# A change to a kernel

A Trainium2 kernel in raw Bass. Each change is traced through the code before it is run; then its result is given, and at the end why.

## The inputs

From the reference program:

~~~python
D_MODEL = 1024
BATCH = 1
SEQ = 512
DEPTH = 1
N_HEADS = 16
HEAD_DIM = D_MODEL // N_HEADS
N_MIXERS = 2
CHUNK = 64
LEFT_CHUNKS = 8
BAND = (LEFT_CHUNKS + 1) * CHUNK
REL_CLIP = 128
N_REL = (CHUNK - 1) + REL_CLIP + 1
Q_BLOCK = 128
D_FF = int(math.ceil(D_MODEL * 8 / 3 / 256) * 256)
N_A_LAYERS = (DEPTH + N_MIXERS - 1) // N_MIXERS
RMS_EPS = 1e-6
N_BRANCH = 4
BRANCH_WIDTH = 512
EPS = 1e-6
GM_GROUPS = 4
GM_CHUNK = 128
GM_GROUP_DIM = BRANCH_WIDTH // GM_GROUPS
DSA_HEADS = 4
DSA_HEAD_DIM = BRANCH_WIDTH // DSA_HEADS
DSA_LATENT = 128
IDX_HEADS = 4
IDX_DIM = 64
TOPK_MAX = 256
CONV_WIDTH = 3
FOX_HEADS = 4
FOX_HEAD_DIM = BRANCH_WIDTH // FOX_HEADS
W = BRANCH_WIDTH
IN_SPLITS = (
    W, W, W,
    W, DSA_LATENT, IDX_HEADS * IDX_DIM, IDX_DIM, IDX_HEADS, W,
    W, W, W, W,
    W, W, W, FOX_HEADS, W,
    N_BRANCH * D_MODEL,
)
IN_WIDTH = sum(IN_SPLITS)
_drawn_inputs = setup_inputs
def setup_inputs(seed=0):
    out = dict(first_inputs(seed))
    for name, value in second_inputs(seed + 1).items():
        if name != "x":
            out[name + "_2"] = value
    return out
def setup_inputs(seed=0):
    import zlib
    import numpy as np
    out = dict(_drawn_inputs(seed))
    spreads = {}
    factors = {'g_post_mix': 3.314,
     'g_pre_ffn': 3.199,
     'g_post_ffn': 4.819,
     'norm_g_2': 4.023,
     'gm_ln_g_2': 28.183,
     'gm_ln_b_2': 64.0,
     'gm_b_s_2': 6.193,
     'dsa_kv_g_2': 22.882,
     'dsa_w_uk_2': 4.159,
     'fox_b_f_2': 50.424}
    for name, (base, spread) in spreads.items():
        noise = np.random.default_rng([zlib.crc32(name.encode()), seed]).standard_normal(out[name].shape)
        drawn = base * np.exp(spread * noise) if base else spread * noise
        out[name] = __import__('jax').numpy.asarray(drawn.astype(out[name].dtype))
    for name, factor in factors.items():
        out[name] = (out[name] * factor).astype(out[name].dtype)
    return out
~~~

## The kernel

This version passes the check below. Parts that the changes do not touch are left out, as marked.

~~~python
from contextlib import ExitStack
import numpy as np
import concourse.bass as bass
from concourse import mybir
F32 = mybir.dt.float32
F32R = mybir.dt.float32r
ACT = mybir.ActivationFunctionType
ALU = mybir.AluOpType
AX_X = mybir.AxisListType.X
P = 128
S = 512
TT = S // P
D = 1024
KD = D // P
# ... lines 15 to 19 left out
FC = FF // P
PLAIN, UP_QUADS = 2, 5
HALF_FC = FC // 2
DOWN_CHUNKS = ((0, 4), (4, 8), (8, HALF_FC))
N_DOWN = len(DOWN_CHUNKS)
ST = S // 2
W = 512
KW = W // P
# ... lines 28 to 35 left out
BLK = 2048
RING = 2
PARTS = 4
PLAIN_22, CHAIN_1, CHAIN_2 = 2, 3, 4
AHEAD_SLOT, AHEAD_RAW = 3, 5
# ... lines 41 to 54 left out
PRODUCTS = 7
# ... lines 56 to 59 left out
X, V, Z, Y = range(4)
COLUMN_BANK = (X, Z, V, X, X, X, Z)
# ... lines 62 to 65 left out
G_11, G_12, G_SUM_2, G_SUM_1, G_PAIR, G_SUM_4, G_22 = range(PRODUCTS)
GATE_BANK = (X, V, X, V, X, V, X)
GATE_OPENS = (G_11, G_12, G_SUM_1)
N_BESIDE = 2
QLAT_AT = ((0, 1, 0), (0, 1, 2), (1, 0, 1), (1, 0, 3))
ROW_PARTS = ("11", "12", "22", "21")
ROW_OPERANDS = ("11", "21", "sum1", "22", "sum2", "pair", "sum4")
ROW_LEFT = ("a11", "a12", "s1", "s4", "s2", "s3", "a22")
ROW_BANK = (X, V, Z, Z, X, X, X)
GROUPS = [f"down{b}" for b in range(N_DOWN)] + [f"quad{f}" for f in range(len(GATE_QUADS))] + ["out"]
OUT_OPERANDS = ("21", "sum4", "11", "sum1", "sum2", "pair", "22")
OUT_LEFT = {"a12": (0, 0), "a22": (0, ST), "a11": (KW, 0), "s1": (KW, ST), "s2": (0, 0), "s3": (0, ST), "s4": (KW, 0)}
OUT_BANK = (Z, Y, X, V, X, X, V)
OUT_AHEAD, OUT_RING = (0, 1, 3), (2, 4, 5, 6)
OUT_TILES = (2, 3, 0, 1)
AHEAD_AT = (3, 5)
# ... lines 82 to 91 stand in the diff
           9: [("s3", 0)], 10: [("s3", 1)], 11: [("s3", 2)]}
DOWN_ORDER = [(b, r) for b in range(N_DOWN) for r in range(2)]
DOWN_LAST = [(0, 0), (0, 1), (1, 0), (2, 0), (1, 1), (2, 1)]
def plan():
    first, use, done, n, e, open_blocks = {}, {}, [], 0, 0, 0
    def add(name, blocks, uses):
        nonlocal n, e, open_blocks
        first[name], use[name] = n, e
# ... lines 100 to 136 left out
    for half in range(2):
# ... lines 138 to 142 left out
        for half in range(2 if f >= 2 else 0):
# ... lines 144 to 150 left out
def places():
    slot, loads, at, summed, blocks, ordinary, count = {}, {}, {}, {}, 0, 0, [0] * 5
# ... lines 153 to 197 left out
        g, part = GROUPS.index("out"), OUT_OPERANDS[j]
        if part in SUMS:
# ... lines 200 to 202 left out
    split_at, last = {}, {}
# ... lines 204 to 208 left out
        last[b] = max((o for o in range(b) if split_at[o] == split_at[b]), default=None)
    return slot, loads, at, summed, blocks, split_at, last
SLOT, LOADS, STREAM_AT, SUMMED, N_BLOCKS, SPLIT_AT, BEFORE = places()
# ... lines 212 to 215 left out
U_DSA = U_FOX + BH * TT
N_UNITS = len(UNITS)
# ... lines 218 to 224 left out
NCOL = {n: i for i, n in enumerate(NORMS)}
# ... lines 226 to 239 left out
SCOL = {n: i for i, n in enumerate(SQUARES)}
def build(nc, dram, out):
    ctx = ExitStack()
    with ctx:
        def sb(name, shape, dt=F32):
            return ctx.enter_context(nc.sbuf_tensor(name, shape, dt))
        def sem(name):
            return ctx.enter_context(nc.semaphore(name))
        w_ring = [sb(f"w_raw{i}", [P, BLK]) for i in range(RING)]
        w_hi = [sb(f"w_hi{i}", [P, BLK], F32R) for i in range(RING)]
        w_lo = [sb(f"w_lo{i}", [P, BLK], F32R) for i in range(RING)]
        with nc.sbuf_tensor("xT_f32", [P, 2, KD, S], F32) as xT_f32:
# ... lines 252 to 256 left out
        g_post = sb("g_post", [P, D])
        with nc.sbuf_tensor("act_f32", [P, 2, 3 * KW, S], F32) as act_f32, nc.sbuf_tensor("arena_r", [P, 13576], F32R) as arena_r:
# ... lines 259 to 305 left out
        w_hi, w_lo = [*w_hi, act_hi[:, 6:6 + KW, :].rearrange("p c s -> p (c s)")], [*w_lo, arena_r[:, 2048:2048 + BLK]]
# ... lines 307 to 320 left out
        left_hi, left_lo = ([part[:, 0:6, :].rearrange("p c (x s) -> p (c x) s", s=ST) for part in parts]
                            for parts in ((act_hi, xT_hi), (act_lo, xT_lo)))
# ... lines 323 to 365 left out
        out_x = xT_f32[:, 0, :, :].rearrange("p c s -> p (c s)").rearrange("p (t d) -> p t d", d=D)
        out_m = [view(12040, D), view(8192, D), view(2048, D), view(3072, D)]
        out_junk = view(8192 + D, W)
        bank = [ctx.enter_context(nc.psum_tensor(f"bank{i}", [P, S], F32)) for i in range(4)]
        sc = [ctx.enter_context(nc.psum_tensor(f"sc{i}", [P, S], F32)) for i in range(2)]
# ... lines 371 to 373 left out
        up_bank = [[bank[0], bank[1]], [bank[2], bank[3]], [sc[0], sc[1]]]
# ... lines 375 to 386 left out
        first_rounded, first_rest = sem("first_rounded"), sem("first_rest")
        w_rounded, w_split, w_used = sem("w_rounded"), sem("w_split"), sem("w_used")
# ... lines 389 to 393 left out
        x2_spilled, x2_loaded, aconst_loaded, out_stored = sem("x2_spilled"), sem("x2_loaded"), sem("aconst_loaded"), sem("out_stored")
# ... lines 395 to 400 left out
        xpose_done, xT_rounded, xT_split = sem("xpose_done"), sem("xT_rounded"), sem("xT_split")
# ... lines 402 to 412 left out
        up_full, up_copied, up_added, up_silu, hidden_done = (sem(n) for n in ("up_full", "up_copied", "up_added", "up_silu", "hidden_done"))
# ... lines 414 to 416 left out
        quad_full = sem("quad_full")
# ... lines 418 to 426 left out
        merged_rounded, merged_split = sem("merged_rounded"), sem("merged_split")
        ahead_loaded = [sem(f"ahead_loaded{i}") for i in range(len(OUT_AHEAD))]
        ahead_rounded, ahead_split = sem("ahead_rounded"), sem("ahead_split")
        pool_gained = sem("pool_gained")
        out_left, out_full, out_added = sem("out_left"), sem("out_full"), sem("out_added")
# ... lines 432 to 434 left out
        out_gained, out_a_ready, out_b_ready = sem("out_gained"), sem("out_a_ready"), sem("out_b_ready")
        def freed(e):
            return bank_free[e % 4], e // 4 + 1
        def block_done(eng, b):
            what, count = DONE[b]
            eng.wait_ge({"w_used": w_used, "bank_full": bank_full, "quad_full": quad_full, "up_full": up_full, "down_full": down_full,
                         "out_full": out_full}[what], count)
        def quad_done(eng, f, i, h):
            eng.wait_ge(quad_full, 2 * (PRODUCTS * f + i) + h + 1)
        def bank_half(place):
            return place[:, :].rearrange("p (m s) -> p m s", s=ST)
        def quarter(f, first, tok):
            return [(sig_piece if f else bz_piece)[first // 2 + h][:, :, ST * tok:ST * tok + ST] for h in range(2)]
        def sigmoids(f):
            return 6 * f - 4
        def columns_of(b):
            if FIRST["up0"] <= b < FIRST["a_v"]:
                chunks = KW
                if b >= FIRST["down"]:
                    lo, hi = DOWN_CHUNKS[(b - FIRST["down"]) % N_DOWN]
                    chunks = hi - lo
                return [slice(0, 2 * W), slice(2 * W, W * chunks)]
# ... lines 457 to 464 stand in the diff
        def left_count(name, p):
            return KW + 2 * (list(OUT_LEFT).index(name) - 2) + p + 1
        def last_add(t, half):
            return max(n for n, (_, _, *place) in enumerate(OUT_ADDS) if place == [t, half]) + 1
        def step(steps, n):
            for _ in range(n):
                next(steps, None)
# ... lines 472 to 476 left out
        def part_columns(i):
            return slice(BLK // PARTS * i, BLK // PARTS * (i + 1))
        stream = dram["weights"]
        out_rows = out.rearrange("(t p) d -> p t d", p=P)
        pre_use = {"pre0": 0, "pre1": 1, "pre2": 2}
        def half_at(name, t, j):
            return FIRST_HALVES.index((t, j)) if name == "pre0" else 2 * (TT * pre_use[name] + t) + j
# ... lines 484 to 492 left out
        O_DSA = O_FOX + BH
        block = ctx.enter_context(nc.Block())
        @block.sync
        def _(sp):
            def load(b):
                where = SLOT[b]
                before = [o for o in range(b) if SLOT[o] == where]
                if before:
                    sp.wait_ge(w_split, PARTS * (before[-1] + 1))
# ... lines 502 to 508 left out
            def load_chain(q):
                b = FIRST[f"up{q}"]
                where = SLOT[b, "21"]
# ... lines 512 to 519 left out
            out_tok = out_rows
# ... lines 521 to 587 left out
            sp.dma_start(g_post[:, :], dram["final_g"].partition_broadcast(P)).then_inc(gpost_loaded, 16)
# ... lines 589 to 606 left out
            load_ahead(1)
            loads(quad + 3, FIRST["out"] + 1)
            sp.wait_ge(quad_full, 2 * PRODUCTS * len(QUADS))
            load_ahead(2)
# ... lines 611 to 620 stand in the diff
            nc.gpsimd.memset(ident[:, :], 0.0).then_inc(ident_made, 1)
            nc.gpsimd.memset(cmask[:, :], 0.0).then_inc(masks_made, 1)
            pool.wait_ge(ident_made, 1)
            nc.gpsimd.affine_select(out=ident[:, :], in_=ident[:, :], compare_op=ALU.not_equal, fill=1.0, base=0,
# ... lines 625 to 628 left out
            for place in biases:
                nc.gpsimd.memset(place[0:CHUNK, BIAS_W - CHUNK:BIAS_W], NEG).then_inc(corner_masked, 1)
# ... lines 631 to 635 left out
            def root(name, t):
                n = NCOL[name, t]
                pool.wait_ge(var_done, n + 1)
                nc.gpsimd.tensor_tensor(rstd[:, n:n + 1], var[:, n:n + 1], minus_half[:, :], ALU.pow).then_inc(rstd_done, 1)
# ... lines 640 to 644 left out
            nc.gpsimd.tensor_copy(w_hi[0][:, second], w_raw[0][:, second]).then_inc(second_rounded, 1)
            pool.wait_ge(second_rounded, 1)
            nc.gpsimd.tensor_tensor(w_lo[0][:, second], w_raw[0][:, second], w_hi[0][:, second].bitcast(F32), ALU.subtract).then_inc(second_split, 1)
# ... lines 648 to 650 left out
            def sums_of_weights(g):
# ... lines 652 to 656 left out
                def begin(where, source, done):
                    nc.gpsimd.dma_start(sum_dram[where, :, :], source, max_dma_last_dim=4 * BLK).then_inc(done, 16)
                def add(where, source, done):
                    nc.gpsimd.dma_start(sum_dram[where, :, :], source, accum_op=ALU.add, max_dma_last_dim=4 * BLK).then_inc(done, 16)
# ... lines 661 to 701 left out
            for q in range(UP_QUADS):
                b = FIRST[f"up{q}"]
                pool.wait_ge(up_summed, 2 * q + 2)
                pool.wait_ge(w_split, PARTS * (b + 3 + 1))
# ... lines 706 to 722 left out
                nc.gpsimd.affine_select(out=sel[t][:, P * t:P * (t + 1)], in_=sel[t][:, P * t:P * (t + 1)], compare_op=ALU.is_ge,
                                        fill=ACAUSAL, base=0, pattern=[[-1, P]], channel_multiplier=1).then_inc(score_masked, 1)
            step(weight_sums, 8 * len(GROUPS))
            pool.wait_ge(chain_summed, 16 * 6 * len(GROUPS))
# ... lines 727 to 740 stand in the diff
            def split_parts(b):
                if b >= N_OPERANDS:
                    return
# ... lines 744 to 753 left out
                for i, cols in enumerate(columns_of(b)):
                    if b < RING and i in (0, PARTS // 2):
                        act.wait_ge(w_loaded[b] if i else w_half[b], 16)
                    if (b, i) == (0, 1):
                        continue
                    if (b, i) == (0, 2):
                        act.wait_ge(second_rounded, 1)
                    nc.scalar.activation(w_hi[SPLIT_AT[b]][:, cols], w_raw[SLOT[b]][:, cols], ACT.Copy)\
                        .then_inc(w_rounded, 2 if (b, i) == (0, 2) else PARTS // len(columns_of(b)))
# ... lines 763 to 765 left out
            def read_out(dst, e, func=ACT.Copy):
                act.wait_ge(bank_full, e + 1)
                nc.scalar.activation(dst, bank[e % 4][:, :], func).then_inc(bank_free[e % 4], 1)
# ... lines 769 to 801 left out
            def attention(lo, hi, o_done):
                for i in range(lo, hi + 7):
# ... lines 804 to 827 left out
                    if lo <= i - 3 < hi:
# ... lines 829 to 837 left out
                        else:
                            act.wait_ge(pv_done, u - t - TT + t // 2 * 2 + 2)
                            place = pair_pT[t // 2][:, 0:2 * nk].rearrange("p (j s) -> p j s", s=2 * P)
                            nc.scalar.activation(place[:, :, P * (t % 2):P * (t % 2) + P], tp[:, 0:nk].rearrange("p (j s) -> p j s", s=P),
                                                 ACT.Copy).then_inc(pT_ready, 1)
                    yield
            def bias_load(h):
                if h < HEADS:
                    if h >= 4:
                        act.wait_ge(s_ready, TT * (h - 3))
                    for rows, cols in ((slice(CHUNK, P), slice(0, BIAS_W)), (slice(0, CHUNK), slice(0, BIAS_W - CHUNK))):
                        act.dma_start(biases[h % 4][rows, cols], dram["bias"][h, rows, cols]).then_inc(bias_loaded[h % 4], 16)
            def first_squares(t):
                act.wait_ge(x_tile[t], 16)
                sum_squares("pre0", t, x_sb[:, t, :])
            def round_first(t):
                act.wait_ge(cols_made, 1)
                act.wait_ge(xpose_done, half_at("pre0", t, 0) + 1)
                for c in range(KW):
                    nc.scalar.activation(xT_hi[:, c, P * t:P * t + P], xp[half_at("pre0", t, 0)][:, P * c:P * c + P], ACT.Copy,
                                         scale=g_cols[:, c:c + 1]).then_inc(first_rounded if c < KW - 1 else xT_rounded, 1)
            act.dma_start(g_rows, dram["g_first"].rearrange("(a b) -> a b", b=P)[0:KW, :]).then_inc(rows_loaded, 16)
            parts = split_parts(0)
# ... lines 861 to 867 left out
            round_xT("pre0", 0, (1,))
            step(parts, 2)
            round_xT("pre0", 1, (1,))
            first_squares(3)
            round_xT("pre0", 2)
            round_xT("pre0", 3)
# ... lines 874 to 887 left out
            def queries_out(i):
                e = USE[f"qk{i}"] + 1
                for c in range(2):
                    act.wait_ge(bank_full, e + 1)
                    nc.scalar.activation(q_st[i % 2][pair[c], c, :], bank[e % 4][pair[c], :], ACT.Copy, scale=HD ** -0.5).then_inc(q_rounded, 1)
# ... lines 893 to 1162 left out
            dsa = attention(U_DSA, N_UNITS, dsa_out)
            def split_ahead(i):
                act.wait_ge(ahead_loaded[i], 16)
                for n in range(PARTS):
                    cols = part_columns(n)
# ... lines 1168 to 1238 left out
            def round_left(name):
                for p in range(2):
# ... lines 1241 to 1244 left out
                    else:
                        act.wait_ge(out_left, 2 * (list(OUT_LEFT).index(name) - 3) + p + 1)
                        if name != "s1":
                            act.wait_ge(out_full, {"s2": 2, "s3": 4, "s4": 6}[name])
                        raw = merged_at[{"s1": "a21", "s2": "a11", "s3": "a21", "s4": "a12"}[name]]
                    nc.scalar.activation(mT_hi[:, chunks, tok], raw[:, 2 * p:2 * p + 2, :], ACT.Copy, scale=-1.0 if name == "s2" else 1.0)\
                        .then_inc(merged_rounded, 1)
# ... lines 1252 to 1268 stand in the diff
            split(FIRST["out"] + 1)
            round_left("s2")
            split(FIRST["out"] + 2)
            round_left("s3")
            round_left("s4")
            split(FIRST["out"] + 3)
            for t in range(2):
                squares_out("finala", t, last_add(t, 0), left)
# ... lines 1277 to 1288 stand in the diff
                if b >= N_OPERANDS:
                    return
                for i, cols in enumerate(columns_of(b)):
                    if (b, i) == (0, 1):
                        continue
                    if (b, i) == (0, 2):
                        dve.wait_ge(second_split, 1)
                    each = PARTS // len(columns_of(b))
                    dve.wait_ge(w_rounded, PARTS * b + each * (i + 1))
                    nc.vector.tensor_tensor(w_lo[SPLIT_AT[b]][:, cols], w_raw[SLOT[b]][:, cols], w_hi[SPLIT_AT[b]][:, cols].bitcast(F32),
                                            ALU.subtract).then_inc(w_split, 2 if (b, i) == (0, 2) else each)
                    yield
            def split(b):
                step(split_parts(b), PARTS)
            def begin_variance(name, t):
                n, first = NCOL[name, t], SCOL[name + "a", t]
                dve.wait_ge(sumsq_done, first + 1)
                nc.vector.tensor_scalar(var[:, n:n + 1], sumsq[:, first:first + 1], 1.0 / D, EPS, ALU.mult, ALU.add).then_inc(var_begun, 1)
            def variance(name, t, width):
                n = NCOL[name, t]
                if name in halves:
                    second = SCOL[name + "b", t]
                    dve.wait_ge(sumsq_done, second + 1)
                    dve.wait_ge(var_begun, TT * halves.index(name) + t + 1)
                    nc.vector.scalar_tensor_tensor(out=var[:, n:n + 1], in0=sumsq[:, second:second + 1], scalar=1.0 / width, in1=var[:, n:n + 1],
                                                   op0=ALU.mult, op1=ALU.add).then_inc(var_done, 1)
                else:
                    only = SCOL[name, t]
                    dve.wait_ge(sumsq_done, only + 1)
                    nc.vector.tensor_scalar(var[:, n:n + 1], sumsq[:, only:only + 1], 1.0 / width, EPS, ALU.mult, ALU.add).then_inc(var_done, 1)
# ... lines 1319 to 1322 left out
            def scale_first(t, h):
                part = slice(W * h, W * h + W)
                if t < 2 and h == 0:
                    n = NCOL["pre0", t]
                    dve.wait_ge(rstd_done, n + 1)
                    nc.vector.tensor_scalar(xn[:, t, part], x_sb[:, t, part], rstd[:, n:n + 1], None, ALU.mult).then_inc(xn_done, 1)
                    return
                if t >= 2:
                    dve.wait_ge(xpose_done, half_at("pre0", t - 2, h) + 1)
                dve.wait_ge(first_gain, 16)
                scale_rows(xn[:, t % 2, part], x_sb[:, t, part], "pre0", t, g_first[:, part]).then_inc(xn_done, 1)
# ... lines 1334 to 1336 left out
                    nc.vector.tensor_scalar(xT_hi[:, c, P * t:P * t + P], xp[half_at("pre0", t, 0)][:, P * c:P * c + P], g_cols[:, c:c + 1], None,
                                            ALU.mult).then_inc(first_rounded if c < KW - 1 else xT_rounded, 1)
# ... lines 1339 to 1342 left out
                    nc.vector.scalar_tensor_tensor(out=xT_lo[:, c, tok], in0=xp[half_at("pre0", t, 0)][:, P * c:P * c + P], scalar=g_cols[:, c:c + 1],
                                                   in1=xT_hi[:, c, tok].bitcast(F32), op0=ALU.mult, op1=ALU.subtract)\
# ... lines 1345 to 1390 left out
            def attention(lo, hi, o_done, o_done_early=None):
                for i in range(lo, hi + 7):
# ... lines 1393 to 1426 left out
                    if lo <= i - 1 < hi:
# ... lines 1428 to 1432 left out
                        nc.vector.tensor_scalar(s_ring[:, u % 4, 0:nk], s_ring[:, u % 4, 0:nk], rinv[:, u % 4:u % 4 + 1], None,
                                                ALU.mult).then_inc(pn_ready, 1)
                    if o_done_early and lo <= i - 5 < hi:
                        o_done_early(i - 5)
                    yield
            dve.wait_ge(rows_turned, 1)
            nc.vector.tensor_copy(g_cols, tp[:, 0:KW]).then_inc(cols_made, 1)
# ... lines 1440 to 1448 stand in the diff
            step(parts, 1)
            split_first(1)
            scale_first(1, 1)
            step(parts, 2)
            variance("pre0", 2, D)
            split_xT("pre0", 0, (1,))
            split_xT("pre0", 1, (1,))
            scale_first(2, 0)
            scale_first(2, 1)
            variance("pre0", 3, D)
            scale_first(3, 0)
            scale_first(3, 1)
            split_xT("pre0", 2)
            split(1)
            split_xT("pre0", 3)
# ... lines 1464 to 1750 left out
            for c in range(2):
                e = USE["qi"] + c
                for p in range(2):
                    dve.wait_ge(qi_rounded, 2 * c + p + 1)
                    last = nc.vector.tensor_tensor(qi_st[pair[1 - p], 2 * c + p, :], bank[e % 4][pair[p], :], qi_st[pair[p], 2 * c + p, :].bitcast(F32),
# ... lines 1756 to 1970 left out
            def split_left(name):
                for p in range(2):
                    chunks, tok = out_left_piece(name, p)
                    raw = merged_at[{"a11": "a11", "s1": "a21", "s2": "a11", "s3": "a21", "s4": "a12"}[name]][:, 2 * p:2 * p + 2, :]
                    hi, lo = mT_hi[:, chunks, tok].bitcast(F32), mT_lo[:, chunks, tok]
# ... lines 1976 to 1980 left out
            def make_left(name):
                plus, minus, op, place, ready = {"s1": ("a22", "a21", ALU.subtract, "a21", None), "s2": ("a21", "a11", ALU.add, "a11", "a11"),
# ... lines 1983 to 1995 left out
            def add_out(n):
                j, r, t, half = OUT_ADDS[n]
                cols, source = slice(W * half, W * half + W), out_bank[OUT_BANK[j]][r % 2][:, :]
                if (j, r) in ((PRODUCTS - 1, 1), (PRODUCTS - 1, 2)):
                    cols, source = slice(W + W // 2 * (r - 1), W + W // 2 * r), out_bank[Z][r - 1][:, 0:W // 2]
# ... lines 2001 to 2005 left out
            def gain_out(t, half):
                cols = slice(W * half, W * half + W)
                dve.wait_ge(gpost_loaded, 16 * 5)
                dve.wait_ge(out_added, last_add(t, half))
                nc.vector.tensor_tensor(out_m[t][:, cols], out_x[:, t, cols], g_post[:, cols], ALU.mult).then_inc(out_gained, 1)
            def norm_out(t, half):
                cols = slice(W * half, W * half + W)
                dve.wait_ge(gpost_loaded, 16 * 5)
                dve.wait_ge(out_added, last_add(t, half))
                scale_rows(out_m[t][:, cols], out_x[:, t, cols], "final", t, g_post[:, cols]).then_inc(out_b_ready, 1)
# ... lines 2016 to 2046 left out
            gain_out(2, 0)
            gain_out(2, 1)
            add_out(13)
            add_out(14)
            begin_variance("final", 2)
            variance("final", 2, D)
            add_out(15)
            begin_variance("final", 3)
            variance("final", 3, D)
            def variance_last(name, signal):
                n, k = NCOL["final", OUT_TILES[-1]], SCOL[name, OUT_TILES[-1]]
                dve.wait_ge(sumsq_done, k + 1)
                dve.wait_ge(var_begun, TT * len(halves) + (signal is var_done))
                nc.vector.scalar_tensor_tensor(out=var[:, n:n + 1], in0=sumsq[:, k:k + 1], scalar=1.0 / D, in1=var[:, n:n + 1],
                                               op0=ALU.mult, op1=ALU.add).then_inc(signal, 1)
            add_out(16)
            norm_out(3, 0)
# ... lines 2064 to 2072 stand in the diff
            def product(ps, hi_l, lo_l, hi_r, lo_r, first, last, onto=False):
# ... lines 2074 to 2079 stand in the diff
                if 0 <= e - USE["a_v"] < 2:
                    pe.wait_ge(down_added, e - USE["a_v"] + 1)
                if 2 <= e - USE["a_v"] < 4:
                    pe.wait_ge(c21_free, e - USE["a_v"] - 1)
                if 0 <= e - USE["branch_d0"] < 4:
                    pe.wait_ge(*((gate_copied, 8 * 2 + 6 + e % 2 + 1) if e % 4 >= 2 else (gate_folded, 6 * 2 + 4 + e % 2 + 1)))
# ... lines 2086 to 2095 stand in the diff
                        step(steps, 1)
            def feature_major(b, e, chunks, kc, rhs_hi, rhs_lo, steps=None, at=((),) * 4):
                for c in range(chunks):
                    open_bank(e + c)
                    feature_chunk(b, e + c, c, kc, rhs_hi, rhs_lo, steps=steps, at=at[c], arriving=c == 0)
            def token_major(first, e, counts, wid, lhs_hi, lhs_lo, before=None, after=None, order=None, rest_last={}):
                blocks = first if isinstance(first, tuple) else tuple(range(first, first + len(counts)))
                total = sum(counts)
                for i, t, *some in order or [(i, t) for i in range(len(counts)) for t in range(TT)]:
                    b, kc, k0 = blocks[i], counts[i], sum(counts[:i])
                    ks = some[0] if some else range(kc)
# ... lines 2107 to 2110 left out
                    for k in ks:
                        if t == 0:
                            pe.wait_ge(w_split, PARTS * b + k * PARTS // max(kc, PARTS) + 1)
                        at = BLK // max(kc, KD // 2) * k
# ... lines 2115 to 2128 left out
                    if (i, t) in rest_last:
                        rest_last[i, t]()
                        for k in ks:
                            at = BLK // max(kc, KD // 2) * k
# ... lines 2133 to 2189 left out
                transpose_tile("pre0", 1, (0,))
# ... lines 2191 to 2196 left out
                transpose_tile("pre0", 0, (1,))
                transpose_tile("pre0", 1, (1,))
# ... lines 2199 to 2202 left out
                transpose_tile("pre0", 2)
# ... lines 2204 to 2206 left out
                transpose_tile("pre0", 3)
# ... lines 2208 to 2217 left out
            def attention(lo, hi, operands, group, begin, finish, joined=None):
                for i in range(lo, hi + 7):
# ... lines 2220 to 2244 left out
                    if not joined and lo <= i - 5 < hi and UNITS[i - 5][2] % 2:
# ... lines 2246 to 2251 left out
                        for j in range(t + 1):
                            first = max(j, t - 1)
                            at = P * (2 * j + first - t + 1)
# ... lines 2255 to 2265 left out
            transpose_tile("pre0", 0, (0,))
# ... lines 2267 to 2279 left out
            def mha_values(g):
# ... lines 2281 to 2285 left out
                for j in range(TT):
                    for c in range(QK_HEADS):
                        h = QK_HEADS * g + c
                        at = head_pT_at[h % 3] + S * j
# ... lines 2290 to 2292 left out
            for i in range(HEADS // QK_HEADS):
                at = (((), ()), (MHA_FIRST_AT, MHA_AT), (MHA_AT, MHA_AT))[min(i, 2)]
# ... lines 2295 to 2310 left out
            for half in range(2):
                tok = slice(S // 2 * half, S // 2 * half + S // 2)
                for i in range(2):
# ... lines 2314 to 2319 left out
                    for c in range(2):
                        if half == 0:
                            open_bank(e + c)
                        at = ((), (((3,), (0,))[c]))[i] if half == 0 else ()
                        feature_chunk(b, e + c, c, KD, xT_hi, xT_lo, tok, full=half == 1, steps=last_tiles, at=at,
                                      arriving=half == 0 and c == 0)
            x_hi, x_lo = ({f"x{k + 1}{t + 1}": part[:, KW * k:KW * k + KW, ST * t:ST * t + ST] for k in range(2) for t in range(2)} for part in (xT_hi, xT_lo))
# ... lines 2327 to 2341 left out
            def up_quad(q):
                for i, name in enumerate(COLUMN_X):
                    where, o = COLUMN_BANK[i], FIRST[f"up{q}"] + i
                    opens = where not in COLUMN_BANK[:i]
                    if name in FORMS:
                        pe.wait_ge(up_split, FORMS.index(name) + 1)
# ... lines 2348 to 2357 stand in the diff
                        last.then_inc(up_full, 1)
            for q in range(UP_QUADS):
                up_quad(q)
# ... lines 2361 to 2364 left out
            for j in range(PRODUCTS):
                opens, order = ROW_BANK[j] not in ROW_BANK[:j], DOWN_LAST if j == PRODUCTS - 1 else DOWN_ORDER
                for b, r in order:
                    o, (lo, hi), place = FIRST["down"] + N_DOWN * j + b, DOWN_CHUNKS[b], down_bank[ROW_BANK[j]][r]
                    if b == 0:
                        down_bank_ready(j, r)
                    if r == 0:
# ... lines 2372 to 2381 stand in the diff
            def tile_ready(i, t, ks):
                pe.wait_ge(xT_rounded if (i, t) == (0, TT - 1) else xT_split, half_at("pre2", t, i) + 1)
            token_major(FIRST["a_v"], USE["a_v"], (4, 4), W, xT_hi, xT_lo, tile_ready,
                        transposes_at("pre2", {(1, 1, 0): 2, (1, 2, 2): 3}),
                        ((0, 0), (0, 1), (1, 0), (1, 1), (0, 2), (1, 2), (0, 3), (1, 3)),
                        {(0, TT - 1): lambda: pe.wait_ge(xT_split, half_at("pre2", TT - 1, 0) + 1)})
# ... lines 2388 to 2446 left out
            small = small_products()
# ... lines 2448 to 2478 left out
            def gate_bank_ready(f, i, h):
# ... lines 2480 to 2505 left out
                if i == G_22:
                    pe.wait_ge(gate_folded, 6 * f + 2 + h + 1)
            def gate_quad(br):
                f = GATE_QUADS[br]
                b = FIRST[f"quad{f}"]
                for i, name in enumerate(GATE_X):
                    o = b + i
                    if name in FORMS:
                        pe.wait_ge(form_split, FORMS.index(name) + 1)
# ... lines 2515 to 2524 stand in the diff
                                if m == 0 and k == 0 and f in (1, 2):
                                    step(dsa, 1)
                                if f == 0 and i == G_22 and (h, m, k) in QLAT_AT:
                                    step(small, 1)
                        last.then_inc(quad_full, 1)
            gate_quad("bz")
            pe.wait_ge(prep_free, N_PREP)
            dsa = attention(U_DSA, N_UNITS, dsa_operands, TT, lambda g: pe.wait_ge(o_free, O_DSA + g), dsa_finish)
# ... lines 2533 to 2542 left out
            def out_bank_ready(j, r):
# ... lines 2544 to 2551 left out
                if j >= 4:
                    pe.wait_ge(out_added, {(4, 0): 5, (4, 1): 6, (5, 0): 9, (5, 1): 10, (6, 0): 7, (6, 1): 2}[j, r])
            for j, name in enumerate(OUT_LEFT):
                opens = OUT_BANK[j] not in OUT_BANK[:j]
                k0, tok0 = OUT_LEFT[name]
                for r in range(2):
                    tok = slice(tok0 + P * r, tok0 + P * r + P)
                    out_bank_ready(j, r)
                    final = (j, r) == (PRODUCTS - 1, 1)
                    for part in range(2 if final else 1):
                        place = out_bank[Z][part][:, 0:W // 2] if final else out_bank[OUT_BANK[j]][r][:, :]
                        for k in range(KW):
                            at = W * k + W // 2 * part
                            cols = slice(at, at + (W // 2 if final else W))
                            if j in OUT_AHEAD:
                                where = AHEAD_SLOT + OUT_AHEAD.index(j)
                                if r == 0:
                                    pe.wait_ge(ahead_split, PARTS * OUT_AHEAD.index(j) + k + 1)
                            else:
                                o = FIRST["out"] + OUT_RING.index(j)
                                where = SPLIT_AT[o]
# ... lines 2573 to 2582 left out
    part = w[rows][:, cols].reshape(-1, P, len(cols)).transpose(1, 0, 2)
# ... lines 2584 to 2587 left out
def weight_stream(a):
# ... lines 2589 to 2592 left out
    def token_blocks(w, rows, cols, step=4):
# ... lines 2594 to 2605 left out
    for q in range(UP_QUADS):
        at = P * (PLAIN + KW * q)
# ... lines 2608 to 2610 left out
    for lo, hi in DOWN_CHUNKS:
# ... lines 2612 to 2615 left out
    def cols(*names):
# ... lines 2617 to 2633 left out
        for half in range(2):
# ... lines 2635 to 2676 left out
~~~

## The check

Each version is built for the chip and then run in the instruction-level simulator with its race detector on. The run must end, and the outputs must be finite and agree with the reference within bounds. A version can fail by a data race, a semaphore race, a deadlock, NaN or inf, wrong values, a read of memory that it has not written, or a refusal by the build. The simulator fills memory that was never written with NaN and refuses most reads of bytes that still belong to an earlier tile. The race detector takes semaphore waits and drains, with what follows from them, as order. Queue order serves between TensorE's matmuls and transposes, except in the row-tile case below; on another engine it does not order a compute instruction's write after an earlier compute instruction's read, whatever the distance. It also counts as data races, when nothing orders them, two engines on one PSUM bank and 32-partition quadrant, reads included; two matmuls from different row tiles of one tiling mode into one bank and quadrant; and two Pool instructions in which different Q7 cores both read or both write the same 16 partitions, the cores being counted from each operand's start partition. A wait on an engine's compute instruction covers its earlier compute instructions. Most reads of SBUF or PSUM bytes last written under another tensor's name are refused, padding included.

## Change 1, to the kernel above

~~~diff
--- before.py
+++ after.py
@@ -82,10 +82,10 @@
 OUT_ADDS = [(0, 0, 0, 0), (0, 1, 1, 0), (1, 0, 2, 0), (1, 1, 3, 0), (2, 0, 0, 0), (2, 1, 1, 0), (3, 0, 2, 1), (3, 1, 3, 1), (4, 0, 0, 1),
             (4, 1, 1, 1), (3, 1, 1, 1), (5, 0, 2, 0), (5, 0, 2, 1), (5, 1, 3, 0), (5, 1, 3, 1), (6, 0, 0, 1), (6, 1, 1, 1), (6, 2, 1, 1)]
 OUT_GAINS = [(2, 0), (2, 1)]
-OUT_POOL_GAINS = [(0, 0), (1, 0)]
+OUT_POOL_GAINS = [(0, 0), (1, 0), (3, 1)]
 MHA_AT, MHA_FIRST_AT, PAIR_AT, ONE_AT = (1, 3, 5, 7), (3, 5, 7), (0, 4), (0,)
 TAIL_AT = (1, 3, 5, 6, 8, 9, 11, 12, 14, 15), (1, 2, 4, 5, 7, 8)
-SMALL_AT = (((1, 3, 4, 6, 7), (1, 3, 5, 7)), ((0, 3, 6), (0, 4)), ((0, 4), (0, 4)), ((), ()))
+SMALL_AT = (((1, 3, 4, 6, 7), (1, 3, 6, 7)), ((0, 3, 6), (0, 4)), ((0, 4), (0, 4)), ((), ()))
 SUMS_FROM = 8
 LEFT_MADE = [("s1", 0), ("s2", 0), ("s1", 1), ("s2", 1), ("s1", 2), ("s2", 2), ("s4", 0), ("s4", 1), ("s4", 2), ("s3", 0), ("s3", 1), ("s3", 2)]
 MAKE_AT = {1: [("s1", 1), ("s2", 1)], 2: [("s1", 2)], 3: [("s2", 2)], 4: [("s4", 0)], 5: [("s4", 1)], 7: [("s4", 2)],
@@ -457,8 +457,6 @@
             return [slice(BLK // PARTS * i, BLK // PARTS * (i + 1)) for i in range(PARTS)]
         def pieces(b):
             return slice(*DOWN_CHUNKS[b])
-        def out_cut(t):
-            return {OUT_TILES[0]: D, OUT_TILES[1]: 0}.get(t, W)
         def out_left_piece(name, p):
             k, tok = OUT_LEFT[name]
             return slice(k + 2 * p, k + 2 * p + 2), slice(tok, tok + ST)
@@ -611,10 +609,13 @@
             sp.wait_ge(x2_spilled, 16)
             sp.dma_start(out_x, x2_tok).then_inc(x2_loaded, 16)
             loads(FIRST["out"] + 1, N_OPERANDS)
-            for t, pieces_done in zip(OUT_TILES[1:], (2, 3, 4)):
-                sp.wait_ge(out_b_ready, pieces_done)
-                sp.dma_start(out_tok[:, t, out_cut(t):D], out_m[t][:, out_cut(t):D]).then_inc(out_stored, 16)
-            sp.wait_ge(out_stored, 16 * 2 * len(OUT_TILES[1:]))
+            sp.wait_ge(out_b_ready, 1)
+            sp.wait_ge(out_a_ready, 2)
+            sp.dma_start(out_tok[:, 3, :], out_m[3][:, :]).then_inc(out_stored, 16)
+            for t in range(2):
+                sp.wait_ge(out_b_ready, t + 2)
+                sp.dma_start(out_tok[:, t, W:D], out_m[t][:, W:D]).then_inc(out_stored, 16)
+            sp.wait_ge(out_stored, 16 * 6)
         @block.gpsimd
         def _(pool):
             nc.gpsimd.memset(minus_half[:, :], -0.5).then_inc(masks_made, 1)
@@ -727,14 +728,17 @@
             pool.wait_ge(pair_summed, 16 * 2 * len(GROUPS))
             nc.gpsimd.drain()
             pool.wait_ge(gpost_loaded, 16 * 5)
-            for t in range(2):
-                if t == 0:
-                    pool.wait_ge(out_added, last_add(0, 0))
-                    pool.wait_ge(merged_split, left_count("s3", 1))
-                else:
-                    pool.wait_ge(out_gained, OUT_GAINS.index((2, 1)) + 1)
-                nc.gpsimd.tensor_tensor(out_m[t][:, 0:W], out_x[:, t, 0:W], g_post[:, 0:W], ALU.mult).then_inc(pool_gained, 1)
-            for t in OUT_TILES:
+            def gain_out(t, half):
+                cols = slice(W * half, W * half + W)
+                pool.wait_ge(out_added, last_add(t, half))
+                nc.gpsimd.tensor_tensor(out_m[t][:, cols], out_x[:, t, cols], g_post[:, cols], ALU.mult).then_inc(pool_gained, 1)
+            pool.wait_ge(merged_split, left_count("s3", 1))
+            gain_out(0, 0)
+            pool.wait_ge(out_gained, OUT_GAINS.index((2, 1)) + 1)
+            gain_out(1, 0)
+            root("final", 2)
+            gain_out(3, 1)
+            for t in OUT_TILES[1:]:
                 root("final", t)
         @block.scalar
         def _(act):
@@ -1252,17 +1256,17 @@
             def squares_out(name, t, n, cols):
                 act.wait_ge(out_added, n)
                 sum_squares(name, t, out_x[:, t, cols], out_junk[:, 0:cols.stop - cols.start])
-            def scale_out(i, t):
+            def scale_out(i, t, part=slice(0, W)):
                 n = NCOL["final", t]
                 act.wait_ge(rstd_done, n + 1)
-                if t < 2:
-                    act.wait_ge(pool_gained, OUT_POOL_GAINS.index((t, 0)) + 1)
+                if t == OUT_TILES[0]:
+                    act.wait_ge(out_gained, OUT_GAINS.index((t, 1)) + 1)
                 else:
-                    act.wait_ge(out_gained, OUT_GAINS.index((t, 1)) + 1)
-                part = slice(0, out_cut(t))
+                    act.wait_ge(pool_gained, OUT_POOL_GAINS.index((t, part.start // W)) + 1)
                 nc.scalar.activation(out_m[t][:, part], out_m[t][:, part], ACT.Copy, scale=rstd[:, n:n + 1]).then_inc(out_a_ready, 1)
-                act.wait_ge(out_a_ready, i + 1)
-                act.dma_start(out_rows[:, t, part], out_m[t][:, part]).then_inc(out_stored, 16)
+                if (t, part) != (OUT_TILES[1], right):
+                    act.wait_ge(out_a_ready, i + 1)
+                    act.dma_start(out_rows[:, t, part], out_m[t][:, part]).then_inc(out_stored, 16)
             left, right = slice(0, W), slice(W, D)
             round_left("a11")
             round_left("s1")
@@ -1277,12 +1281,13 @@
             for t in (2, 3):
                 squares_out("finala", t, last_add(t, 0), left)
                 squares_out("finalb", t, last_add(t, 1), right)
-            scale_out(0, 2)
+            scale_out(0, 2, slice(0, D))
             squares_out("finalb", 0, last_add(0, 1), right)
             squares_out("finalb", 1, last_add(1, 1) - 1, slice(W, W + W // 2))
+            scale_out(1, 3, right)
             squares_out("finalc", 1, last_add(1, 1), slice(W + W // 2, D))
-            scale_out(1, 0)
-            scale_out(2, 1)
+            scale_out(2, 0)
+            scale_out(3, 1)
         @block.vector
         def _(dve):
             def split_parts(b):
@@ -1440,9 +1445,9 @@
             variance("pre0", 0, D)
             scale_first(0, 0)
             variance("pre0", 1, D)
+            scale_first(1, 0)
             dve.wait_ge(cols_made, 1)
             round_first(0)
-            scale_first(1, 0)
             parts = split_parts(0)
             split_first(0)
             scale_first(0, 1)
@@ -2064,9 +2069,8 @@
             variance("final", 0, D)
             add_out(17)
             variance_last("finalb", var_begun)
-            norm_out(3, 1)
+            norm_out(0, 1)
             variance_last("finalc", var_done)
-            norm_out(0, 1)
             norm_out(1, 1)
         @block.tensor
         def _(pe):
@@ -2074,6 +2078,11 @@
                 nc.tensor.matmul(ps, hi_l, hi_r, start=first, stop=False, skip_group_check=onto)
                 nc.tensor.matmul(ps, hi_l, lo_r, start=False, stop=False, skip_group_check=onto)
                 return nc.tensor.matmul(ps, lo_l, hi_r, start=False, stop=last, skip_group_check=onto)
+            def product_high(ps, hi_w, hi_x, lo_x, first):
+                nc.tensor.matmul(ps, hi_w, hi_x, start=first, stop=False, skip_group_check=True)
+                nc.tensor.matmul(ps, hi_w, lo_x, start=False, stop=False, skip_group_check=True)
+            def product_rest(ps, lo_w, hi_x, last):
+                return nc.tensor.matmul(ps, lo_w, hi_x, start=False, stop=last, skip_group_check=True)
             def open_bank(e):
                 if e >= 4:
                     pe.wait_ge(bank_free[e % 4], e // 4)
@@ -2086,10 +2095,12 @@
             def feature_chunk(b, e, c, kc, rhs_hi, rhs_lo, tok=slice(0, S), full=True, steps=None, at=(), arriving=False):
                 for k in range(kc):
                     if arriving and k * PARTS % kc < PARTS:
+                        pe.wait_ge(w_rounded, PARTS * b + k * PARTS // kc + 1)
+                    w = slice(BLK // kc * k + P * c, BLK // kc * k + P * c + P)
+                    product_high(bank[e % 4][:, tok], w_hi[SPLIT_AT[b]][:, w], rhs_hi[:, k, tok], rhs_lo[:, k, tok], k == 0)
+                    if arriving and k * PARTS % kc < PARTS:
                         pe.wait_ge(w_split, PARTS * b + k * PARTS // kc + 1)
-                    w = slice(BLK // kc * k + P * c, BLK // kc * k + P * c + P)
-                    last = product(bank[e % 4][:, tok], w_hi[SPLIT_AT[b]][:, w], w_lo[SPLIT_AT[b]][:, w], rhs_hi[:, k, tok], rhs_lo[:, k, tok],
-                                   k == 0, k == kc - 1)
+                    last = product_rest(bank[e % 4][:, tok], w_lo[SPLIT_AT[b]][:, w], rhs_hi[:, k, tok], k == kc - 1)
                     if full and k == kc - 1:
                         last.then_inc(bank_full, 1)
                     if k in at:
@@ -2348,10 +2359,25 @@
                     moving_hi, moving_lo = (up_form_hi[name], up_form_lo[name]) if name in FORMS else (x_hi[name], x_lo[name])
                     for h in range(2):
                         up_bank_ready(q, i, h)
+                        if h == 0:
+                            for m in range(2):
+                                for k in range(KW):
+                                    if m == 0:
+                                        pe.wait_ge(w_rounded, PARTS * o + k + 1)
+                                    at = W * k + P * m
+                                    product_high(up_bank[where][h][:, ST * m:ST * m + ST], w_hi[SPLIT_AT[o]][:, at:at + P], moving_hi[:, k, :],
+                                                 moving_lo[:, k, :], opens and m == 0 and k == 0)
+                            for m in range(2):
+                                for k in range(KW):
+                                    if m == 0:
+                                        pe.wait_ge(w_split, PARTS * o + k + 1)
+                                    at = W * k + P * m
+                                    last = product_rest(up_bank[where][h][:, ST * m:ST * m + ST], w_lo[SPLIT_AT[o]][:, at:at + P], moving_hi[:, k, :],
+                                                        k == KW - 1)
+                            last.then_inc(up_full, 1)
+                            continue
                         for m in range(2):
                             for k in range(KW):
-                                if h == 0 and m == 0:
-                                    pe.wait_ge(w_split, PARTS * o + k + 1)
                                 at = W * k + P * (2 * h + m)
                                 last = product(up_bank[where][h][:, ST * m:ST * m + ST], w_hi[SPLIT_AT[o]][:, at:at + P], w_lo[SPLIT_AT[o]][:, at:at + P],
                                                moving_hi[:, k, :], moving_lo[:, k, :], opens and m == 0 and k == 0, k == KW - 1, True)
@@ -2372,10 +2398,15 @@
                         pe.wait_ge(lhs_split, N_DOWN * j + b + 1)
                     for k in range(lo, hi):
                         if r == 0:
+                            pe.wait_ge(w_rounded, PARTS * o + k - lo + 1)
+                        tok, cols = slice(P * r, P * r + P), slice(W * (k - lo), W * (k - lo) + W)
+                        nc.tensor.matmul(place[:, :], left_hi[j % 2][:, k, tok], w_hi[SPLIT_AT[o]][:, cols], start=opens and k == 0, stop=False,
+                                         skip_group_check=not opens)
+                        nc.tensor.matmul(place[:, :], left_lo[j % 2][:, k, tok], w_hi[SPLIT_AT[o]][:, cols], start=False, stop=False, skip_group_check=not opens)
+                        if r == 0:
                             pe.wait_ge(w_split, PARTS * o + k - lo + 1)
-                        tok, cols = slice(P * r, P * r + P), slice(W * (k - lo), W * (k - lo) + W)
-                        last = product(place[:, :], left_hi[j % 2][:, k, tok], left_lo[j % 2][:, k, tok], w_hi[SPLIT_AT[o]][:, cols], w_lo[SPLIT_AT[o]][:, cols],
-                                       opens and k == 0, k == HALF_FC - 1, not opens)
+                        last = nc.tensor.matmul(place[:, :], left_hi[j % 2][:, k, tok], w_lo[SPLIT_AT[o]][:, cols], start=False, stop=k == HALF_FC - 1,
+                                                skip_group_check=not opens)
                     last.then_inc(down_full, 1)
                     if j == PRODUCTS - 1 and (b, r) in ((2, 0), (1, 1)):
                         transpose_tile("pre2", r)
@@ -2515,10 +2546,28 @@
                     for h in range(2):
                         gate_bank_ready(f, i, h)
                         place = gate_bank[f][GATE_BANK[i]][h]
+                        if h == 0:
+                            for m in range(2):
+                                for k in range(KW):
+                                    if m == 0:
+                                        pe.wait_ge(w_rounded, PARTS * o + k + 1)
+                                    at = W * k + P * m
+                                    product_high(place[:, ST * m:ST * m + ST], w_hi[SPLIT_AT[o]][:, at:at + P], x_hi[name][:, k, :], x_lo[name][:, k, :],
+                                                 i in GATE_OPENS and m == 0 and k == 0)
+                                    if m == 0 and k == 0 and f in (1, 2):
+                                        step(dsa, 1)
+                                    if f == 0 and i == G_22 and (h, m, k) in QLAT_AT:
+                                        step(small, 1)
+                            for m in range(2):
+                                for k in range(KW):
+                                    if m == 0:
+                                        pe.wait_ge(w_split, PARTS * o + k + 1)
+                                    at = W * k + P * m
+                                    last = product_rest(place[:, ST * m:ST * m + ST], w_lo[SPLIT_AT[o]][:, at:at + P], x_hi[name][:, k, :], k == KW - 1)
+                            last.then_inc(quad_full, 1)
+                            continue
                         for m in range(2):
                             for k in range(KW):
-                                if h == 0 and m == 0:
-                                    pe.wait_ge(w_split, PARTS * o + k + 1)
                                 at = W * k + P * (2 * h + m)
                                 last = product(place[:, ST * m:ST * m + ST], w_hi[SPLIT_AT[o]][:, at:at + P], w_lo[SPLIT_AT[o]][:, at:at + P],
                                                x_hi[name][:, k, :], x_lo[name][:, k, :], i in GATE_OPENS and m == 0 and k == 0, k == KW - 1, True)
~~~

### Trace

1. The hunks, in order.
 - `OUT_POOL_GAINS` gains (3,1). `SMALL_AT` moves one step from k=5 to k=6.
 - `out_cut` goes.
 - SP stores: tile 3 whole after `out_b_ready`≥1 and `out_a_ready`≥2, then tiles 0 and 1 right halves, total 16*6.
 - Pool: a helper `gain_out`, a third gain into `out_m[3]` right, `root("final", 2)` moved before it.
 - ACT `scale_out` takes a part; a new scale of tile 3 right, its store left to SP.
 - DVE opening: `scale_first(1, 0)` moves above `round_first(0)`.
 - DVE tail: `norm_out(3, 1)` goes, `norm_out(0, 1)` moves up.
 - PE: `product_high`/`product_rest`; feature, up, down and gate loops wait `w_rounded` first and `w_split` later.

2. Tail counts. DVE `out_b_ready`: (3,0)→1, (0,1)→2, (1,1)→3. ACT `out_a_ready`: tile 2→1, tile 3 right→2, tile 0→3, tile 1→4; its own waits are i+1 = 1, 3, 4. SP asks for b≥1 and a≥2, then b≥2, b≥3. Stores: SP three, ACT three (tiles 2, 0, 1), so 96 = 16*6. These agree.

3. Does the Pool write to `out_m[3]` right meet another access? `out_m[3]` is `view(3072, D)`, so its right half begins at 3584, the same offsets as part of `arena_r[2048:2048 + BLK]`, if the view is of that arena. The write waits `out_added`≥`last_add(3, 1)` = 15, so `out_x` is finished there and products j≤5 have been consumed. For j=6 the passing DVE gains (2,0) and (2,1) already wrote `out_m[2]`, the lower half of that span, before add 13, so a j=5 or j=6 use of that weight slot would already have raced. ACT's read waits `pool_gained`≥3 (index 2 plus 1). DVE writes only the left half of tile 3. GpSimd works on SBUF only here, which is legal. No conflict in the printed lines.

4. Is there a cycle in the tail? Pool `root("final", 2)` needs DVE `variance("final", 2, D)`, after add 14. That needs ACT squares of tile 2, which need adds up to 13. ACT's tile 3 squares need 14 and 15, both issued before `begin_variance("final", 2)`. ACT tile 3 scaling waits root 3, which needs `variance("final", 3, D)`, before add 16. `norm_out(0, 1)` needs root 0, from `variance("final", 0, D)` before add 17, and `finalc` on ACT needs add 17, also earlier. Root order stays 2, 3, 0, 1. No cycle.

5. PE split products. Up, h=0: where `opens`, m=0 k=0 starts and clears the bank's bits and m=1 columns then overwrite where bits are clear; `product_rest` adds where bits are set. The last rest increments `up_full` once, and `continue` skips the old body. h=1 uses later columns of the same chunks, already awaited. Gate is alike: h=0 (m,k) = (1,0), (1,2) step `small` in the high loop, h=1 (0,1), (0,3) in the old loop, so four steps remain; `dsa` steps once for each h.

6. Does `w_rounded` cover `w_hi`? For b=0 ACT increments 1, then 2 after `second_rounded`, then 1: value 2 cannot appear before the Pool part is rounded. Up and down blocks have two pieces of 2 each; chunk 2 needs 3, hence the second piece. The third down block has 3 chunks (HALF_FC = 11), second piece 1024:1536, count 4. Overwriting a slot still waits for PE's completion count, and PE still waits `w_split` before finishing.

7. Does the low moving part lose cover from `w_split`? Down shows `lhs_split` before the k loop; the up and gate forms show `up_split` and `form_split`. For feature chunks the lines before the call are left out. In DVE's opening `step(parts, 1)` precedes `split_first(1)`, so part 0 of block 0 in `w_split` did not cover tile 1's low half; an explicit wait must have served there, in the opening products. Nothing is shown to break here.

8. DVE opening, new order: `scale_first(0, 0)`, `variance("pre0", 1, D)`, `scale_first(1, 0)`, wait `cols_made`, `round_first(0)`, `split_first(0)`. `xn_done` still counts tile 0 as 1, tile 1 as 2. Variance 1 already preceded `round_first(0)`, so the printed lines give no cycle.

9. Who else rounds first halves? DVE's run shows `round_first(0)` only, followed by `split_first` for 0 and 1. ACT defines its own `round_first(t)`; its call is left out, but tile 1's first half has no other printed rounder, and ACT's later printed calls take only `(1,)` for tiles 0 and 1. So ACT rounds tile 1. Both bodies end `.then_inc(first_rounded if c < KW - 1 else xT_rounded, 1)`: DVE and ACT share two semaphores, three increments on `first_rounded` and one on `xT_rounded` each.

10. What ordered them before? ACT `round_first(1)` waits `cols_made`≥1 and `xpose_done` for (1,0). PE's transpose of that half needs `scale_first(1, 0)`'s output, counted by `xn_done`. In the old order that instruction stood after `round_first(0)` on DVE, and a wait on an engine's compute instruction covers its earlier compute instructions. So DVE's four increments preceded ACT's four: `first_rounded` 1..3 meant tile 0, 4..6 tile 1; `xT_rounded` 1 meant tile 0.

11. After the change, `xn_done`=2 comes before `round_first(0)` issues. `cols_made` is also earlier. PE may transpose tile 0 then tile 1; DVE needs `xpose_done` for (0,0), ACT for (1,0). Nothing printed makes ACT wait for DVE's rounding.

12. Who waits? DVE `split_first(0)` reads `xT_hi[:, c, tok].bitcast(F32)` just written by DVE. The Trainium skill's VectorE page says that a same-engine read after write is not made safe by the pipeline drain; the check asks for a wait or an explicit drain here, and the only signals from those writes are these two semaphores. The wait line is left out, but a wait for tile 0's c=0 may be a count of `first_rounded`, and a tile 0 count can now be met by ACT's tile 1 increment. Likewise `xT_rounded`≥1, counted as `half_at(...) + 1`, with (0,0) first. Could a count above both tiles be used? For tile 0 that would have deferred the split behind tile 1; `split_first(0)` stood before `split_first(1)` with parts between them, which suggests per-tile counts. The suspicion stands.

13. The riskiest tail access is the Pool write to `out_m[3]`, closed by `out_added`≥15 and `pool_gained`≥3. The fault is at the opening: removing the `xn_done` order leaves two engines' increments of `first_rounded` and `xT_rounded` unordered, with low-count waits that either can meet. It depends on left-out wait lines only for the exact counts. The forecast is a semaphore race, met before any data fault that would follow from it.

Verdict before the run: it fails with a semaphore race (chance of passing: 20 in 100).

### Result

The version failed with a semaphore race.

~~~text
SemaphoreRace: Activation (I-756) increments semaphore 111:first_rounded from 3 to 4 and is not ordered after PE (I-6504)'s wait for it >= 2, which can be met by DVE (I-3057) (incremented it to 2) and also by this update: on hardware the wait may pass after either.
~~~

## Trying a fix

Steps 9 to 12 found this fault. The Activation update I-756 (`first_rounded` 3 to 4) fits tile 1, and DVE I-3057 (to 2) tile 0; the exposed wait is PE I-6504's `>= 2`. ACT must wait for DVE's last tile 0 increment, on `xT_rounded`, which keeps the earlier `scale_first(1, 0)`.

~~~diff
--- before.py
+++ after.py
@@ -857,4 +857,5 @@
             def round_first(t):
                 act.wait_ge(cols_made, 1)
+                act.wait_ge(xT_rounded, t)
                 act.wait_ge(xpose_done, half_at("pre0", t, 0) + 1)
                 for c in range(KW):
~~~

For tile 1 the new wait asks `xT_rounded >= 1`, DVE's last increment in `round_first(0)`. It covers the three on `first_rounded`, so ACT's updates follow every tile 0 increment. DVE's rounding does not need ACT's tile 1 rounding, so no cycle appears. The remaining risks are left-out waits at the opening that leaned on `xn_done`, and a later fault in PE's split products or the tail that this one hid. Chance of passing: 75 in 100.

The patched version passed the check.

The run confirms that ordering ACT's tile 1 increments behind DVE's tile 0 increments removes the race, with `scale_first(1, 0)` still early; the patched version was not run on a chip. The patch cures the fault. It gives up overlap between DVE's tile 0 rounding and ACT's tile 1 rounding, an overlap that the passing kernel did not allow either. Moving `scale_first(1, 0)` back behind `round_first(0)` is another place to mend. The split products and the tail passed only together with it.

## Why change 1 failed

For a wait for at least a count, an increment that it did not count is safe when ordered after the wait or after the increments that it counted. This rule comes from the check. Before the change DVE's rounding stood ahead of `scale_first(1, 0)`, whose `xn_done` count led through PE's transpose to ACT; the body of that transpose, with its wait, is left out, and this link is inferred. With `scale_first(1, 0)` ahead, ACT's update from 3 to 4 is ordered neither after PE's wait for 2 nor after DVE's increment to 2.

On a chip the engines run unsynchronized, per the Trainium skill's overview, so PE could read unrounded columns of `xT_hi`; harm is possible, not run.

The trace in hindsight. Steps 9 to 11 decided it: two writers of one semaphore, and the lost order through `scale_first(1, 0)`. The message bears out that ACT rounds tile 1, which step 9 inferred since the call is left out. Step 12 is incomplete: it looked for the waiter only on DVE's `split_first(0)`, whose wait line is left out and which the message neither confirms nor refutes, and it missed PE's wait, whose line is left out too. Step 7 rested on left-out waits, and the pass of the patched version, with the same feature loop, settles it for the simulator. The pass likewise closes the tail doubts of steps 2 to 4 there.

To carry over. When an instruction is moved ahead of increments on a semaphore that two engines raise, check whether its old place was what ordered one engine's increments before the other's. If it was, and the waits are for at least a count, the later increments are safe when they still come after either the waits that do not count them or the increments that those waits count.
